# A change to a kernel

A Trainium2 kernel in raw Bass for eight cores. Each change is traced through the code before it is run; then its result is given, and at the end why.

## The inputs

From the reference program:

~~~python
D_MODEL = 1024
BATCH = 16
SEQ = 2048
DEPTH = 1
HEAD_DIM = 64
ROPE_DIM = HEAD_DIM // 4
ROPE_THETA = 500000.0
Q_BLOCK = 128
NSA_HEADS = 8
NSA_GROUPS = 2
NSA_HPG = NSA_HEADS // NSA_GROUPS
CMP_LEN = 32
CMP_STRIDE = 16
CMP_HIDDEN = 256
SLC_LEN = 64
SLC_TOPK = 8
WINDOW = 512
FORCE_BONUS = 1.0e4
DIFF_HEADS = 4
DIFF_V_DIM = 2 * HEAD_DIM
FFN_HIDDEN = ((8 * D_MODEL // 3 + 255) // 256) * 256
DEEPNORM_ALPHA = (2 * DEPTH) ** 0.25
DEEPNORM_BETA = (8 * DEPTH) ** -0.25
NEG = -1.0e30
LN_EPS = 1e-5
RMS_EPS = 1e-5
NSA_Q = NSA_HEADS * HEAD_DIM
NSA_KV = NSA_GROUPS * HEAD_DIM
DIFF_QK = DIFF_HEADS * 2 * HEAD_DIM
DIFF_V = DIFF_HEADS * DIFF_V_DIM
IN_WIDTHS = (NSA_Q, NSA_KV, NSA_KV, NSA_KV, NSA_KV, NSA_KV, NSA_KV, 3 * NSA_HEADS,
             DIFF_QK, DIFF_QK, DIFF_V, 2 * D_MODEL)
IN_IS_VALUE = (False, False, True, False, True, False, True, False, False, False, True, False)
def setup_inputs(seed: int = 0) -> dict:
    key = jax.random.key(seed)
    ks = jax.random.split(key, 20)
    D = D_MODEL
    beta = DEEPNORM_BETA
    def nrm(k, shape, scale):
        return jax.random.normal(k, shape, jnp.float32) * scale
    x = nrm(ks[0], (BATCH, SEQ, D), 1.0)
    in_keys = jax.random.split(ks[1], len(IN_WIDTHS))
    w_in = jnp.concatenate(
        [nrm(kk, (DEPTH, D, w), D ** -0.5 * (beta if is_v else 1.0))
         for kk, w, is_v in zip(in_keys, IN_WIDTHS, IN_IS_VALUE)], axis=-1)
    cmp_pe = nrm(ks[2], (DEPTH, 2, CMP_LEN, HEAD_DIM), 0.1)
    cmp_w1 = nrm(ks[3], (DEPTH, 2, CMP_LEN * HEAD_DIM, CMP_HIDDEN), (CMP_LEN * HEAD_DIM) ** -0.5)
    cmp_b1 = nrm(ks[4], (DEPTH, 2, CMP_HIDDEN), 0.01)
    cmp_w2 = nrm(ks[5], (DEPTH, 2, CMP_HIDDEN, HEAD_DIM), CMP_HIDDEN ** -0.5)
    diff_lambda = nrm(ks[6], (DEPTH, 4, HEAD_DIM), 0.1)
    diff_norm_g = 1.0 + nrm(ks[7], (DEPTH, DIFF_V_DIM), 0.01)
    w_branch_a = nrm(ks[8], (DEPTH, NSA_Q, D), NSA_Q ** -0.5 * beta)
    w_branch_b = nrm(ks[9], (DEPTH, DIFF_V, D), DIFF_V ** -0.5 * beta)
    w_o = nrm(ks[10], (DEPTH, D, D), D ** -0.5 * beta)
    ln1_g = 1.0 + nrm(ks[11], (DEPTH, D), 0.01)
    ln1_b = nrm(ks[12], (DEPTH, D), 0.01)
    w_gate_up = nrm(ks[13], (DEPTH, D, 2 * FFN_HIDDEN), D ** -0.5 * beta)
    w_down = nrm(ks[14], (DEPTH, FFN_HIDDEN, D), FFN_HIDDEN ** -0.5 * beta)
    ln2_g = 1.0 + nrm(ks[15], (DEPTH, D), 0.01)
    ln2_b = nrm(ks[16], (DEPTH, D), 0.01)
    return {"x": x, "w_in": w_in, "cmp_pe": cmp_pe, "cmp_w1": cmp_w1, "cmp_b1": cmp_b1,
            "cmp_w2": cmp_w2, "diff_lambda": diff_lambda, "diff_norm_g": diff_norm_g,
            "w_branch_a": w_branch_a, "w_branch_b": w_branch_b, "w_o": w_o,
            "ln1_g": ln1_g, "ln1_b": ln1_b, "w_gate_up": w_gate_up, "w_down": w_down,
            "ln2_g": ln2_g, "ln2_b": ln2_b}
~~~

## The kernel

This version passes the check below. Parts that the changes do not touch are left out, as marked.

~~~python
import itertools
import math
from contextlib import ExitStack
import numpy as np
import concourse.bass as bass
import concourse.mybir as mybir
from concourse.bass_utils import run_bass_kernel_spmd
F32 = mybir.dt.float32
BF16 = mybir.dt.bfloat16
AF = mybir.ActivationFunctionType
ALU = mybir.AluOpType
AX = mybir.AxisListType
SEQ = 2048
DM = 1024
NTT = 16
NQ = 4
NSEQ = 2
NCORES = 8
BIG = -30000.0
ALPHA = 2.0 ** 0.25
LAMBDA_INIT = 0.8 - 0.6 * math.exp(0.0)
LN_EPS = 1e-5
RMS_EPS = 1e-5
FFN_H = 2816
NHC = 22
OFF = {}
# ... lines 27 to 31 left out
def _rotary(bases):
    bases = list(bases)
    return [b + 8 * r + i for r in range(2) for b in bases for i in range(8)]
def _kmajor(w):
    K, N = w.shape
    return np.ascontiguousarray(w.reshape(K // 128, 128, N).transpose(1, 0, 2))
# ... lines 38 to 56 left out
    out["wo"] = _kmajor(np.asarray(inp["w_o"], np.float32)[0])
    wgu = np.asarray(inp["w_gate_up"], np.float32)[0]
    g = wgu[:, :FFN_H].reshape(DM, NHC, 128)
    u = wgu[:, FFN_H:].reshape(DM, NHC, 128)
    gu = np.concatenate([g, u], axis=2).reshape(DM, NHC * 256)
    out["wgu"] = _kmajor(gu)
    out["wdn"] = _kmajor(np.asarray(inp["w_down"], np.float32)[0])
    w1 = np.asarray(inp["cmp_w1"], np.float32)[0]
    w1r = w1.reshape(2, 16, 128, 2, 128).transpose(0, 3, 2, 1, 4)
    out["w1"] = np.ascontiguousarray(w1r.reshape(4, 128, 16, 128))
    w2 = np.asarray(inp["cmp_w2"], np.float32)[0]
    w2k = np.concatenate([w2[0], w2[0]], axis=1)
    out["w2k"] = _kmajor(w2k)
    out["w2v"] = _kmajor(w2[1])
    b1 = np.asarray(inp["cmp_b1"], np.float32)[0]
    out["b1"] = np.ascontiguousarray(b1.reshape(2, 2, 128).transpose(2, 0, 1).reshape(128, 4))
    pe = np.asarray(inp["cmp_pe"], np.float32)[0]
    pet = pe.reshape(2, 2, 8, 2, 64).transpose(3, 4, 0, 2, 1)
    out["pet"] = np.ascontiguousarray(pet.reshape(128, 32))
    dl = np.asarray(inp["diff_lambda"], np.float32)[0].reshape(1, 256)
    out["dl"] = np.ascontiguousarray(np.broadcast_to(dl, (128, 256)))
    out["ng"] = np.ascontiguousarray(np.asarray(inp["diff_norm_g"], np.float32)[0].reshape(128, 1))
    for n in ("ln1_g", "ln1_b", "ln2_g", "ln2_b"):
        v = np.asarray(inp[n], np.float32)[0].reshape(1, DM)
        out[n] = np.ascontiguousarray(np.broadcast_to(v, (128, DM)))
    out.update(make_consts())
    return out
_CONSTS = None
def make_consts():
    global _CONSTS
    if _CONSTS is not None:
        return _CONSTS
    c = {}
    c["ident"] = np.eye(128, dtype=np.float32)
    c["ones"] = np.ones((128, 128), np.float32)
    half = 8
    inv = (500000.0 ** (-(np.arange(half, dtype=np.float32) * 2.0 / 16.0))).astype(np.float32)
    ang = np.arange(SEQ, dtype=np.float32)[:, None] * inv[None, :]
    cos = np.cos(ang).astype(np.float32).T
    sin = np.sin(ang).astype(np.float32).T
    rc = np.tile(cos, (16, 1))
    rs = np.concatenate([np.tile(sin, (8, 1)), -np.tile(sin, (8, 1))])
    c["ropec"] = rc
    c["ropes"] = rs
    k = np.arange(128)[:, None]
    q = np.arange(128)[None, :]
    tri = np.zeros((128, 256), np.float32)
    tri[:, 0:128] = np.where(k <= q, 0.0, BIG)
    tri[:, 128:256] = np.where(q < k, 0.0, BIG)
    c["tri"] = tri
    e = np.zeros((32, SEQ), np.float32)
    e[np.arange(SEQ) // 64, np.arange(SEQ)] = 1.0
    c["efull"] = e
    ov = np.zeros((128, 33), np.float32)
    cs = np.arange(127)[:, None] * 16
    ss = np.arange(32)[None, :] * 64
    ovl = np.clip(np.minimum(cs + 32, ss + 64) - np.maximum(cs, ss), 0, None).astype(np.float32) / 32.0
    ov[:127, :32] = ovl
    ov[:127, 32] = 1.0
    c["ovaug"] = ov
    valid = np.zeros((128, 16, 32), np.float32)
    addc = np.zeros((128, 16, 32), np.float32)
    for n in range(16):
        tt = n * 128 + np.arange(128)
        tb = (tt // 64)[:, None]
        j = np.arange(32)[None, :]
        v = j <= tb
        f = (j == 0) | (j == tb) | (j == tb - 1)
        valid[:, n, :] = v
        addc[:, n, :] = np.where(v, np.where(f, 1.0e4, 0.0), -1.0)
    c["selvalid"] = valid.reshape(128, 512)
    c["seladdc"] = addc.reshape(128, 512)
    _CONSTS = c
    return c
IN_SHAPES = {
    "x": [NSEQ * SEQ, DM],
    "wn": [128, 8, 10 * 128], "wnv": [128, 8, 280],
    "wd": [128, 8, 10 * 128], "wdv": [128, 8, 512], "wgm": [128, 8, 2048],
    "wa": [128, 4, 1024], "wb": [128, 4, 1024], "wo": [128, 8, 1024],
    "wgu": [128, 8, NHC * 256], "wdn": [128, NHC, 1024],
    "w1": [4, 128, 16, 128], "w2k": [128, 2, 128], "w2v": [128, 2, 64], "b1": [128, 4], "pet": [128, 32],
    "dl": [128, 256], "ng": [128, 1],
    "ln1_g": [128, DM], "ln1_b": [128, DM], "ln2_g": [128, DM], "ln2_b": [128, DM],
    "ident": [128, 128], "ones": [128, 128], "ropec": [128, SEQ], "ropes": [128, SEQ], "tri": [128, 256],
    "efull": [32, SEQ], "ovaug": [128, 33], "selvalid": [128, 512],
    "seladdc": [128, 512],
}
KB = 1024
BASE = 16512
SHARED = {
    "npp": "proj projV cmp1 cmp2", "nap": "nqk npv selT yT",
    "dpp": "dproj dprojV", "dap": "dqk dpv dyT gate", "mgp": "gm0 gm1 bra brb", "wop": "wo hpose",
    "ffp": "ffg ffu dn", "npa": "un_a gt xh sgm",
    "daa": "dexp gth", "dap_p": "dmask dsa dsd gfix", "lnp": "lnr lng_p", "mga": "sg0 sg1", "woa": "hbf h1T lnsq lnx",
    "npv": "un_v nrot hb x2 gT", "nav": "nsm cev wev sev nsel maskv ybf ya",
    "dpa": "dun_a vd_a", "dpv": "dun_v drot vd_v", "dav": "dsm dfree dss dy yb", "mgv": "mt0 mt1 mtd", "lnv": "zt lnstat lnh z2 AT",
    "xf0": "xf0 xz0", "xf1": "xf1 xz1", "xf2": "xf2 xz2", "w0": "wbuf0 dwbuf0", "w1": "wbuf1 dwbuf1",
    "w2": "wbuf2 dwbuf2", "w3": "wbuf3 dwbuf3",
    "ln_g": "lng flng", "ln_b": "lnb flnb",
}
SEM_OF = {signal: sem for sem, signals in SHARED.items() for signal in signals.split()}
class Marks:
    def __init__(self, nc, es, known):
        self.nc, self.es, self.known = nc, es, known
        self.sems, self.count, self.values = {}, {}, {}
    def sem(self, signal):
        name = SEM_OF.get(signal, signal)
        if name not in self.sems:
            self.sems[name] = self.es.enter_context(self.nc.semaphore("s_" + name))
            self.count[name] = 0
        return self.sems[name]
    def tick(self, name, point, by=1):
        sem, of = self.sem(name), SEM_OF.get(name, name)
        self.count[of] += by
        self.values[name, point] = self.count[of]
        return sem, by
    def land(self, name, point):
        return self.tick(name, point, 16)
    def at(self, name, point):
        return self.sem(name), self.known.get((name, point), 1)
def build_nc():
    first = bass.Bass("TRN2", target_bir_lowering=False)
    with ExitStack() as es:
        known = emit(first, es, {})
    nc = bass.Bass("TRN2", target_bir_lowering=False)
    with ExitStack() as es:
        emit(nc, es, known)
    return nc
UNITS = [(kind, j, tg) for kind, j in [("r", 0), ("r", 1), ("c", 0), ("c", 1)] + [("q", j) for j in range(4)]
         + [("k", 0), ("k", 1)] for tg in range(4)]
FREED = {"r": ("un_v",), "q": ("un_v",), "c": ("un_v", "un_a"), "k": ("un_v", "un_a")}
NPT = 6
def head_before(k1):
    s, g, Q, hh = k1
    n = (g * NQ + Q) * 4 + hh - 1
    return s, n // 16, n // 4 % 4, n % 4
def nsa_steps(s):
    units = [(s, g, Q) for g in range(2) for Q in range(NQ)]
    out = []
    def head_banks(u, hh):
        Q = u[2]
        d = [(4 * Q + o, 128 * o, 512, "causal") for o in range(4)]
        p = [(4 * Q - 4 + o, 0, 128 * (o + 1), "old") for o in range(4)]
        if Q == 0:
            return [[("win", d[0])], [("win", d[1]), ("win", d[3])], [("win", d[2]), ("sel", d[2])],
                    [("sel", d[1]), ("sel", d[3])], [("sel", d[0])]]
        banks = [[("win", d[0])], [("win", d[1]), ("win", d[3])], [("win", d[2]), ("win", p[1])],
                 [("win", p[2]), ("win", p[0])], [("win", p[3])]]
        banks += [[("sel", (kb, 0, 512, None))] for kb in range(4 * Q)]
        return banks + [[("sel", d[0])], [("sel", d[1]), ("sel", d[3])], [("sel", d[2])]]
    def add(segs, **more):
        out.append({"segs": segs, "width": max(x[7] + x[6] - x[5] for x in segs),
                    "masked": any(x[8] for x in segs), "unit_starts": False, "selT": None, "yT": [], **more})
    def cmp_step(u, hh):
        add([("cmp", u[1], u[2], hh, 0, 0, 512, 0, "cmp", True, True)])
    for hh in range(4):
        cmp_step(units[0], hh)
    for i, u in enumerate(units):
        base = []
        for hh in range(4):
            banks = head_banks(u, hh)
            left = {kind: sum(x[0] == kind for bank in banks for x in bank) for kind in ("win", "sel")}
            full = dict(left)
            for j in range(0, len(banks), 2):
                segs = []
                for jj, bank in enumerate(banks[j:j + 2]):
                    off = 512 * jj
                    for kind, (kb, c0, c1, mask) in bank:
                        segs.append((kind, u[1], u[2], hh, kb, c0, c1, off, mask, left[kind] == full[kind],
                                     left[kind] == 1))
                        left[kind] -= 1
                        off += c1 - c0
                base.append((hh, j + 2 >= len(banks), segs))
        for j, (hh, last, segs) in enumerate(base):
            add(segs, unit=u, unit_starts=j == 0 and u[2] > 0)
            if j < 4 and i + 1 < len(units):
                cmp_step(units[i + 1], j)
        n0 = len(out) - len(base) - (4 if i + 1 < len(units) else 0)
        if i + 1 < len(units) and units[i + 1][2]:
            out[n0 + 12]["selT"] = units[i + 1]
        ends = [n for n in range(n0, len(out)) for x in out[n]["segs"] if x[0] == "sel" and x[10]]
        out[ends[1] + 3]["yT"].append((u, 0))
        if i:
            out[n0 + 2]["yT"].append((units[i - 1], 1))
    for n, st in enumerate(out):
        st["key"] = (s, n)
    return out
FF_HEAD = [(0, 0), (1, 0), (0, 1), (1, 1), (0, 2), (1, 2), (2, 0), (2, 1), (2, 2), (0, 3), (1, 3), (2, 3)]
FF_AFTER = [8, 9, 12, 13, 16, 17]
EARLY = [(3, 0), (3, 1), (0, 0), (0, 1), (1, 0), (1, 1), (2, 0), (2, 1)]
def ff_tile(half, m):
    if half:
        return m // 4, m % 4, m % 3
    jj, tg = FF_HEAD[m] if m < len(FF_HEAD) else (m // 4, m % 4)
    return jj, tg, 2 if m < 4 else (m + 1) % 3
def ff_last(half, jj):
    return FF_HEAD.index((jj, 3)) if half == 0 and jj < 3 else 4 * jj + 3
NDT = 6
def diff_steps(s):
    out = []
    ends = []
    for H in range(4):
        for Q in range(NQ):
            d = [(4 * Q + o, 128 * o) for o in range(4)]
            every = [[(kb, 0, 0, False)] for kb in range(4 * Q)]
            every += [[(*d[0], 0, True)], [(*d[1], 0, True), (*d[3], 384, True)], [(*d[2], 0, True)]]
            for i, segs in enumerate(every):
                out.append({"segs": segs, "H": H, "Q": Q, "f": H * NQ + Q, "first": i == 0, "last": i == len(every) - 1,
                            "masked": segs[0][3], "width": max(off + 512 - c0 for kb, c0, off, m in segs),
                            "rms": None, "level": None})
            ends.append(len(out) - 1)
    for f, m in enumerate(ends[:-1]):
        out[m + 8]["rms"] = f
        out[m + 6]["level"] = f
    todo, u, before = list(enumerate(ends[:-1])), 0, None
    for n, st in enumerate(out):
        if n % 3 == 0:
            slot = None
            if todo and n >= todo[0][1] + 8:
                slot = "turn", todo.pop(0)[0]
            elif u < 32:
                slot, u = ("gate", u), u + 1
            if slot:
                held, before = before, slot
        st["slot"], st["held"], st["part"] = slot, held, n % 3
    assert u == 32 and not todo
    return out
def emit(nc, es, known):
    M = Marks(nc, es, known)
    tick, land, at = M.tick, M.land, M.at
    D = {n: nc.dram_tensor(n, shp, F32, kind="ExternalInput").ap() for n, shp in IN_SHAPES.items()}
    out_d = nc.dram_tensor("out", [NSEQ * SEQ, DM], F32, kind="ExternalOutput").ap()
    pe, act, dve, pool, sp = nc.tensor, nc.scalar, nc.vector, nc.gpsimd, nc.sync
    where = {}
    def region(name, lo, hi):
        where[name] = [BASE + int(lo * KB), BASE + int(hi * KB)]
    def place(reg, name, shape, dt):
        n = 4 if dt == F32 else 2
        for d_ in shape[1:]:
            n *= d_
        off = (where[reg][0] + 63) // 64 * 64
        assert off + n <= where[reg][1], (name, off + n - where[reg][1])
        where[reg][0] = off + n
        return nc.alloc_sbuf_tensor_at(name, shape, dt, offset=off, align_bytes=64).ap()
    ps = es.enter_context(nc.psum_tensor("ps", [128, 8, 512], F32))
    def pb(i):
        return ps[:, i, :]
    def pbf(i):
        return ps[:, i, :].bitcast(BF16)
    region("const", 0, 4)
    ident = place("const", "ident", [128, 128], BF16)
    ones = place("const", "ones", [128, 128], BF16)
    tri = place("const", "tri", [128, 256], BF16)
    tiny_c = place("const", "tiny_c", [128, 1], F32)
    zero_c = place("const", "zero_c", [128, 1], F32)
    mhalf = place("const", "mhalf", [128, 4], F32)
    neglam = place("const", "neglam", [128, 1], F32)
    gcol = place("const", "gcol", [128, 1], F32)
    region("lam", 140, 144)
    dl = place("lam", "dl", [128, 256], F32)
    ng = place("lam", "ng", [128, 1], F32)
    dltmp = place("lam", "dltmp", [128, 128], F32)
    s12 = place("lam", "s12", [128, 2], F32)
    e12 = place("lam", "e12", [128, 2], F32)
    region("xT", 4, 36)
    xT = place("xT", "xT", [128, 8, SEQ], BF16)
    region("x0", 88, 100)
    region("x1", 195, 199)
    xb = [place("x1", f"xb{i}", [128, DM], BF16) for i in range(2)]
    xf = [place("x0", f"xf{i}", [128, DM], F32) for i in range(3)]
    region("y", 36, 68)
    YA = place("y", "YA", [128, 4, SEQ], BF16)
    YB = place("y", "YB", [128, 4, SEQ], BF16)
    region("nsa", 68, 144)
    Tq = [place("nsa", f"Tq{h}", [128, SEQ], BF16) for h in range(8)]
    QU = [place("nsa", f"QU{j}", [128, SEQ], BF16) for j in range(4)]
    KE = [place("nsa", f"KE{g}", [128, SEQ], BF16) for g in range(2)]
    KW = [place("nsa", f"KW{g}", [128, SEQ], BF16) for g in range(2)]
    VSW = place("nsa", "VSW", [128, NTT, 4, 66], BF16)
    GT = place("nsa", "GT", [128, NTT, 24], F32)
    kcmpL = [place("nsa", f"kcmpL{g}", [128, 128], BF16) for g in range(2)]
    kcmpH = [place("nsa", f"kcmpH{g}", [128, 128], BF16) for g in range(2)]
    VC = [place("nsa", f"VC{g}", [128, 98], BF16) for g in range(2)]
    region("rope", 175, 191)
    ropec = place("rope", "ropec", [128, SEQ], F32)
    ropes = place("rope", "ropes", [128, SEQ], F32)
    region("wbuf", 199, 207.5)
    wbuf = [place("wbuf", f"wbuf{i}", [128, 8, 128], BF16) for i in range(4)]
    region("np0", 36, 68)
    region("np1", 144, 170.5)
    w1h = [place("np0", f"w1h{i}", [128, 16, 128], BF16) for i in range(4)]
    Rr = [place("np0", f"Rr{i}", [128, SEQ], BF16) for i in range(2)]
    tmpA = [place("np0", f"tmpA{i}", [128, 512], F32) for i in range(2)]
    tmpB = [place("np0", f"tmpB{i}", [128, 512], F32) for i in range(2)]
    KC2 = [place("np1", f"KC2{i}", [128, 2, 8, 130], BF16) for i in range(2)]
    wnv = place("np1", "wnv", [128, 8, 280], BF16)
    w2k = place("np1", "w2k", [128, 2, 128], BF16)
    w2v = place("np1", "w2v", [128, 2, 64], BF16)
    b1 = place("np1", "b1", [128, 4], F32)
    hb = [place("np1", f"hb{i}", [128, 1], F32) for i in range(4)]
    gT = place("np1", "gT", [128, 4, 2, 128], BF16)
    region("np2", 191, 199)
    xh = [place("np2", f"xh{i}", [128, 256], F32) for i in range(4)]
    x2 = [place("np2", f"x2{i}", [128, 256], F32) for i in range(2)]
    sgm = [place("np2", f"sgm{i}", [128, 256], F32) for i in range(2)]
    region("sel", 170.5, 175)
    selvalid = place("sel", "selvalid", [128, 16, 32], F32)
    seladdc = place("sel", "seladdc", [128, 16, 32], F32)
    region("na1", 144, 170.5)
    PT = [place("na1", f"PT{i}", [128, 1024], BF16) for i in range(NPT)]
    ysum = [place("na1", f"ysum{i}", [128, 4, 4, 64], F32) for i in range(2)]
    ytmp = place("na1", "ytmp", [128, 4, 64], F32)
    ybf = [place("na1", f"ybf{i}", [128, 4, 128], BF16) for i in range(2)]
    d4 = [place("na1", f"d4{i}", [128, 4], F32) for i in range(2)]
    r4 = [place("na1", f"r4{i}", [128, 4], F32) for i in range(2)]
    rg4 = [place("na1", f"rg4{i}", [128, 4], F32) for i in range(2)]
    pn = place("na1", "pn", [128, 4, 32], F32)
    pri = place("na1", "pri", [128, 4, 32], F32)
    top8 = place("na1", "top8", [128, 4, 8], F32)
    nsel = place("na1", "nsel", [128, 128], BF16)
    region("dif", 68, 117)
    QD = place("dif", "QD", [128, 4, SEQ], BF16)
    KD = place("dif", "KD", [128, 4, SEQ], BF16)
    VD = place("dif", "VD", [128, NTT, 4, 130], BF16)
    region("dwb", 199, 207.5)
    dwbuf = [place("dwb", f"dwbuf{i}", [128, 8, 128], BF16) for i in range(4)]
    region("dwv", 191, 199)
    wdv = place("dwv", "wdv", [128, 8, 512], BF16)
    region("dp", 117, 140)
    dtmpA = [place("dp", f"dtmpA{i}", [128, 512], F32) for i in range(2)]
    dtmpB = [place("dp", f"dtmpB{i}", [128, 512], F32) for i in range(2)]
    dRr = [place("dp", f"dRr{i}", [128, SEQ], BF16) for i in range(2)]
    region("da", 117, 147)
    DT = [place("da", f"DT{i}", [128, 1024], BF16) for i in range(NDT)]
    ac = place("da", "ac", [128, 3, 387], F32)
# ... lines 392 to 402 left out
    MT = place("MT", "MT", [128, 8, SEQ], BF16)
# ... lines 404 to 410 left out
    WA = place("mgw", "WA", [128, 4, 1024], BF16)
    WB = place("mgw", "WB", [128, 4, 1024], BF16)
# ... lines 413 to 419 left out
    WO = place("wo1", "WO", [128, 8, 1024], BF16)
# ... lines 421 to 431 left out
    AT = place("ff0", "AT", [128, 11, SEQ], BF16)
# ... lines 433 to 435 left out
    WDN = place("ff1", "WDN", [128, 11, 1024], BF16)
# ... lines 437 to 440 left out
    def early(t):
        return gx[t][:] if t < 2 else (QD, KD)[t % 2][:, t // 2 - 1, :]
    def z(tt):
        return z2acc[:, (tt + 3) % NTT, :]
    def x_rows(s, tt):
        return D["x"][s * SEQ + tt * 128:s * SEQ + (tt + 1) * 128, :]
    def out_rows(s, tt):
        return out_d[s * SEQ + tt * 128:s * SEQ + (tt + 1) * 128, :]
    def end_stage(eng, name, s, k):
        eng.drain().then_inc(*tick("end_" + name, (s, k)))
        for other in ("pe", "act", "dve", "pool", "sp"):
            if other != name:
                eng.wait_ge(*at("end_" + other, (s, k)))
    def proj(bank, w, tg, width=128):
        for k in range(8):
            mm = pe.matmul(pb(bank)[0:width, :], lhsT=w[:, k, :], rhs=xT[:, k, tg * 512:(tg + 1) * 512],
                           start=k == 0, stop=k == 7)
        return mm
    def x_load(s, tt):
        if tt >= 3:
            sp.wait_ge(*at("xb", (s, tt - 3)))
        sp.dma_start(out=xf[tt % 3][:], in_=x_rows(s, tt)).then_inc(*land(f"xf{tt % 3}", (s, tt)))
    def x_turn(s, tt, bank):
        pe.wait_ge(*at("xb", (s, tt)))
        for k in range(8):
            mm = pe.transpose(out=pbf(bank)[:, k * 128:(k + 1) * 128], in_=xb[tt % 2][:, k * 128:(k + 1) * 128],
                              identity=ident[:])
        mm.then_inc(*tick("xpose", (s, tt)))
    def x_cast(s, tt):
        act.wait_ge(*at(f"xf{tt % 3}", (s, tt)))
        if tt >= 2:
            act.wait_ge(*at("xpose", (s, tt - 2)))
        act.copy(out=xb[tt % 2][:], in_=xf[tt % 3][:]).then_inc(*tick("xb", (s, tt)))
    def x_keep(eng, s, tt, bank):
        eng.wait_ge(*at("xpose", (s, tt)))
        to, got = xT[:, :, tt * 128:(tt + 1) * 128], pbf(bank).rearrange("p (k t) -> p k t", k=8)
        if eng is act:
            act.copy(out=to, in_=got).then_inc(*tick("xT_a", (s, tt)))
        else:
            dve.tensor_copy(out=to, in_=got).then_inc(*tick("xT", (s, tt)))
    def pe_x(s):
        for tt in range(NTT):
            if tt >= 8:
                pe.wait_ge(*at("xT", (s, tt - 8)))
            x_turn(s, tt, tt % 8)
        end_stage(pe, "pe", s, "x")
    def act_x(s):
        for tt in range(NTT):
            x_cast(s, tt)
        end_stage(act, "act", s, "x")
    def dve_x(s):
        for tt in range(NTT):
            x_keep(dve, s, tt, tt % 8)
        end_stage(dve, "dve", s, "x")
    def pool_x(s):
        for u in range(4):
            np_weights(s, u)
        end_stage(pool, "pool", s, "x")
    def sp_x(s):
        for tt in range(NTT):
            x_load(s, tt)
        end_stage(sp, "sp", s, "x")
    def np_weights(s, u):
        if u >= 4:
            pool.wait_ge(*at("proj", (s, 4 * (u - 4) + 3)))
        pool.dma_start(out=wbuf[u % 4][:], in_=D["wn"][:, :, u * 128:(u + 1) * 128],
                       max_dma_last_dim=2048).then_inc(*land(f"wbuf{u % 4}", (s, u)))
    def rotate(s, stage, n, p_, cs, a_, b_, to, done):
        key = (s, stage, n)
        sig = "nrot" if stage == "np" else "drot"
        dve.tensor_tensor(out=a_[:], in0=p_, in1=ropec[:, cs], op=ALU.mult)
        dve.tensor_tensor(out=b_[0:64, :], in0=p_[64:128, :], in1=ropes[64:128, cs], op=ALU.mult)
        dve.tensor_tensor(out=b_[64:128, :], in0=p_[0:64, :], in1=ropes[0:64, cs], op=ALU.mult).then_inc(*tick(sig, key))
        dve.wait_ge(*at(sig, key))
        dve.tensor_tensor(out=to[:, cs], in0=a_[:], in1=b_[:], op=ALU.add).then_inc(*tick(done, (s, n)))
# ... lines 516 to 564 left out
    def np_copies(eng, copy, who, s, n):
        kind, j, tg = UNITS[n]
        g = 0 if eng is act else 1
        rows, p_, t0 = slice(64 * g, 64 * g + 64), pb(n % 8), tg * 512
        eng.wait_ge(*at("proj", (s, n)))
        if kind == "c":
            each = p_[rows, :].rearrange("p (c q two) -> p q two c", q=8, two=2)
            to = KC2[j][:, g, :, 32 * tg:32 * tg + 32]
            copy(out=to[0:64], in_=each[:, :, 0, :])
            copy(out=to[64:128], in_=each[:, :, 1, :]).then_inc(*tick(who, (s, n)))
        else:
            copy(out=(KE, KW)[j][g][0:64, t0:t0 + 512], in_=p_[rows, :]).then_inc(*tick(who, (s, n)))
# ... lines 577 to 628 left out
        def gate(it):
            dve.wait_ge(*at("sgm", (s, it)))
            dve.tensor_tensor(out=gT[:, it].rearrange("p g j -> p (g j)"), in0=xh[it][:], in1=sgm[it % 2][:],
                              op=ALU.mult).then_inc(*tick("gT", (s, it)))
# ... lines 633 to 710 left out
    def pe_na(s):
# ... lines 712 to 729 left out
        def values(n):
            st = steps[n]
            pe.wait_ge(*at("nmask" if st["masked"] else "nexp", (s, n)))
            for kind, g, Q, hh, kb, c0, c1, off, mask, opens, closes in st["segs"]:
                k1 = (s, g, Q, hh)
                if opens and k1 != (s, 0, 0, 0):
                    pe.wait_ge(*at({"cmp": "cev", "win": "wev", "sel": "sev"}[kind], head_before(k1)))
                for c in range(c0, c1, 128):
# ... lines 738 to 741 left out
                    else:
                        acc, v0 = (5, 2) if kind == "win" else (4, 0)
                        mm = pe.matmul(pb(acc)[:, 65 * qb:65 * qb + 65], lhsT=p_, rhs=VSW[:, kb, v0 + g, 0:65],
                                       start=opens and c == c0, stop=closes and c + 128 == c1, skip_group_check=True)
            mm.then_inc(*tick("npv", (s, n)))
        turned = []
        def turns(st):
            if st["selT"] is not None:
                u = st["selT"]
                pe.wait_ge(*at("nsel", u))
                if turned:
                    pe.wait_ge(*at(*turned[-1]))
                turned.append(("maskv", u))
                for i in range(4):
                    mm = pe.transpose(out=pbf(7)[0:32, 512 + i * 128:512 + (i + 1) * 128], in_=nsel[:, i * 32:(i + 1) * 32],
                                      identity=ident[:])
                mm.then_inc(*tick("selT", u))
            for u, pair in st["yT"]:
                turn_y(u, pair)
        def turn_y(u, pair):
            pe.wait_ge(*at("ybf", (*u, 2 * pair + 1)))
            if turned:
                pe.wait_ge(*at(*turned[-1]))
            turned.append(("ya", (*u, pair)))
            for qb in range(4):
                mm = pe.transpose(out=pbf(7)[:, qb * 128:(qb + 1) * 128], in_=ybf[pair][:, qb, :], identity=ident[:])
            mm.then_inc(*tick("yT", (*u, pair)))
        pe.wait_ge(*at("ov0", s))
        pe.wait_ge(*at("ov1", s))
        for n in range(len(steps) + 3):
            if n < len(steps):
                scores(n)
            if n >= 3:
# ... lines 775 to 778 left out
    def act_na(s):
        steps = nsa_steps(s)
        for n, st in enumerate(steps):
            b = 2 * (n % 2)
            act.wait_ge(*at("nqk", (s, n)))
            if n >= NPT:
                act.wait_ge(*at("npv", (s, n - NPT)))
            act.activation(out=PT[n % NPT][:, 0:st["width"]],
                           in_=ps[:, b:b + 2, :].rearrange("p a b -> p (a b)")[:, 0:st["width"]], func=AF.Exp,
                           scale=0.125).then_inc(*tick("nexp", (s, n)))
        end_stage(act, "act", s, "na")
    def pool_na(s):
# ... lines 791 to 794 left out
        for n, st in enumerate(steps):
# ... lines 796 to 798 left out
            for kind, g, Q, hh, kb, c0, c1, off, mask, opens, closes in st["segs"]:
                if mask == "cmp":
                    p_ = PT[n % NPT][:, off:off + 512]
                    af = pool.affine_select(out=p_, in_=p_, pattern=[[1, 512]], compare_op=ALU.is_ge, fill=0.0,
                                            base=Q * 512 - 31, channel_multiplier=-16)
                elif mask == "causal":
                    p_ = PT[n % NPT][:, off:off + 128]
                    af = pool.affine_select(out=p_, in_=p_, pattern=[[1, 128]], compare_op=ALU.is_ge, fill=0.0, base=0,
                                            channel_multiplier=-1)
                elif mask == "old":
                    p_ = PT[n % NPT][:, off + c1 - c0 - 128:off + c1 - c0]
                    af = pool.affine_select(out=p_, in_=p_, pattern=[[-1, 128]], compare_op=ALU.is_gt, fill=0.0, base=0,
                                            channel_multiplier=1)
            af.then_inc(*tick("nmask", (s, n)))
        end_stage(pool, "pool", s, "na")
    def dve_na(s):
# ... lines 815 to 818 left out
        def scale_of(k1, branch, den, i):
            s_, g, Q, hh = k1
            col = g * 12 + hh * 3 + branch
            dve.reciprocal(out=r4[i][:], in_=den).then_inc(*tick("nsm", (k1, branch, 0)))
            dve.wait_ge(*at("nsm", (k1, branch, 0)))
            dve.tensor_tensor(out=rg4[i][:], in0=r4[i][:], in1=GT[:, 4 * Q:4 * Q + 4, col], op=ALU.mult).then_inc(
                *tick("nsm", (k1, branch, 1)))
            dve.wait_ge(*at("nsm", (k1, branch, 1)))
            return rg4[i][:].unsqueeze(2).broadcast_to([128, 4, 64])
        def close_cmp(k1):
# ... lines 829 to 839 left out
            dve.tensor_tensor(out=ysum[Q % 2][:, hh], in0=acc[:, :, 0:64], in1=sc, op=ALU.mult).then_inc(*tick("cev", k1))
            if Q and hh:
                dve.wait_ge(*at("nsm", (k1, "p")))
                dve.tensor_tensor(out=pri[:], in0=pri[:], in1=pn[:], op=ALU.add).then_inc(*tick("nsm", (k1, "s")))
# ... lines 844 to 861 left out
        def masks(u):
            s_, g, Q = u
            cs = slice(Q * 512, (Q + 1) * 512)
            dve.wait_ge(*at("selT", u))
            for hh in range(4):
                mk = dve.tensor_copy(out=Tq[g * 4 + hh][64:96, cs], in_=pbf(7)[0:32, 512:1024])
            mk.then_inc(*tick("maskv", u))
        def close_win(k1):
            s_, g, Q, hh = k1
            acc = pb(5)[:, 0:260].rearrange("p (q e) -> p q e", e=65)
            sc = scale_of(k1, 2, acc[:, :, 64], next(turn) % 2)
            dve.tensor_tensor(out=ytmp[:], in0=acc[:, :, 0:64], in1=sc, op=ALU.mult).then_inc(*tick("wev", k1))
            dve.wait_ge(*at("wev", k1))
            dve.tensor_tensor(out=ysum[Q % 2][:, hh], in0=ysum[Q % 2][:, hh], in1=ytmp[:], op=ALU.add).then_inc(
                *tick("nsm", (k1, "w")))
            dve.wait_ge(*at("nsm", (k1, "w")))
        def close_sel(k1):
            s_, g, Q, hh = k1
            acc = pb(4)[:, 0:260].rearrange("p (q e) -> p q e", e=65)
            sc = scale_of(k1, 1, acc[:, :, 64], next(turn) % 2)
            dve.tensor_tensor(out=ytmp[:], in0=acc[:, :, 0:64], in1=sc, op=ALU.mult).then_inc(*tick("sev", k1))
            dve.wait_ge(*at("sev", k1))
            dve.tensor_tensor(out=ybf[hh // 2][:, :, hh % 2 * 64:hh % 2 * 64 + 64], in0=ysum[Q % 2][:, hh], in1=ytmp[:],
                              op=ALU.add).then_inc(*tick("ybf", k1))
        def keep_y(u, pair):
            s_, g, Q = u
            dve.wait_ge(*at("yT", (*u, pair)))
            dve.tensor_copy(out=YA[:, 2 * g + pair, Q * 512:(Q + 1) * 512], in_=pbf(7)[:, 0:512]).then_inc(
                *tick("ya", (*u, pair)))
        for n, st in enumerate(steps):
            if st["selT"] is not None:
                masks(st["selT"])
            for u, pair in st["yT"]:
                keep_y(u, pair)
            for kind, g, Q, hh, kb, c0, c1, off, mask, opens, closes in st["segs"]:
# ... lines 897 to 900 left out
                if kind == "cmp":
                    close_cmp(k1)
                    if Q and hh == 3:
                        choose((s, g, Q))
                elif kind == "win":
# ... lines 906 to 910 left out
    def sp_na(s):
        end_stage(sp, "sp", s, "na")
    def gate_weights(s, t):
        m, half = EARLY[t] if t < 8 else (t // 2, t % 2)
        c0 = (8 * half + m) * 128
        pool.dma_start(out=mwbuf[t % 4][:], in_=D["wgm"][:, :, c0:c0 + 128], max_dma_last_dim=2048).then_inc(
            *land(f"mwbuf{t % 4}", (s, t)))
    def dp_weights(s, u):
        if u >= 4:
            pool.wait_ge(*at("dproj", (s, 4 * (u - 4) + 3)))
        pool.dma_start(out=dwbuf[u % 4][:], in_=D["wd"][:, :, u * 128:(u + 1) * 128],
                       max_dma_last_dim=2048).then_inc(*land(f"dwbuf{u % 4}", (s, u)))
    def dp_taker(n):
        return "dun_v" if n < 8 or n % 2 else "dun_a"
    def pe_dp(s):
        for n in range(40):
# ... lines 927 to 942 left out
    def dp_copy(eng, copy, s, n):
        j, tg = n // 4 - 2, n % 4
        eng.wait_ge(*at("dproj", (s, n)))
        copy(out=(QD if j < 4 else KD)[:, j % 4, tg * 512:(tg + 1) * 512], in_=pb(n % 8)).then_inc(*tick(dp_taker(n), (s, n)))
    def act_dp(s):
        for n in range(8, 40, 2):
            dp_copy(act, act.copy, s, n)
        for tt in range(1, NTT, 2):
            act.wait_ge(*at("dprojV", (s, tt)))
            act.copy(out=VD[:, tt, :, 0:128], in_=pb(tt % 8).rearrange("p (h e) -> p h e", h=4)).then_inc(
                *tick("vd_a", (s, tt)))
        end_stage(act, "act", s, "dp")
# ... lines 955 to 967 left out
    def pool_dp(s):
        for u in range(4, 10):
            dp_weights(s, u)
        pool.wait_ge(*at("dun_v", (s, 7)))
        for t in range(2):
            gate_weights(s, t)
        end_stage(pool, "pool", s, "dp")
# ... lines 975 to 987 left out
    def pe_da(s):
        steps = diff_steps(s)
        def scores(n):
            st = steps[n]
            b = 2 * (n % 2)
            if n >= 2:
                pe.wait_ge(*at("dexp", (s, n - 2)))
            H, Q = st["H"], st["Q"]
            for kb, c0, off, causal in st["segs"]:
                for c in range(2):
                    rows = slice(64 * c, 64 * c + 64)
                    mm = pe.matmul(pb(b + c)[:, off:off + 512 - c0], lhsT=KD[rows, H, kb * 128:(kb + 1) * 128],
                                   rhs=QD[rows, H, Q * 512 + c0:Q * 512 + 512], start=True, stop=True)
            mm.then_inc(*tick("dqk", (s, n)))
        def values(n):
# ... lines 1003 to 1005 left out
            for j, (kb, c0, off, causal) in enumerate(st["segs"]):
                for i in range(8):
                    c, qb = i // 4, i % 4
                    if 128 * qb < c0:
                        continue
                    if st["first"] and f and i % 3 == 0:
                        pe.wait_ge(*at("dfree", (s, f - 1, i // 3)))
                    p0 = 512 * c + off + 128 * qb - c0
                    mm = pe.matmul(pb(4 + i // 3)[:, i % 3 * 129:i % 3 * 129 + 129], lhsT=DT[n % NDT][:, p0:p0 + 128],
                                   rhs=VD[:, kb, st["H"], 0:129], start=st["first"] and i % 3 == 0,
                                   stop=kb == 4 * st["Q"] + qb, skip_group_check=True)
            mm.then_inc(*tick("dpv", (s, n)))
        def gate(st):
            u, part = st["slot"][1], st["part"]
            t, tg = u // 4, u % 4
            if part == 0:
                if tg == 0:
                    pe.wait_ge(*at(f"mwbuf{t % 4}", (s, t)))
                seventh(st)
            for k in range(3 * part, min(3 * part + 3, 8)):
                mm = pe.matmul(pb(7), lhsT=mwbuf[t % 4][:, k, :], rhs=xT[:, k, tg * 512:(tg + 1) * 512], start=k == 0,
                               stop=k == 7)
            if part == 2:
                mm.then_inc(*tick("gate", (s, u)))
        def seventh(st):
            if st["held"]:
                kind, i = st["held"]
                pe.wait_ge(*at("yb" if kind == "turn" else "gth", (s, i)))
        def turn(f):
            pe.wait_ge(*at("dy", (s, f)))
            for qb in range(4):
                mm = pe.transpose(out=pbf(7)[:, qb * 128:(qb + 1) * 128], in_=ydb[f % 2][:, qb, :], identity=ident[:])
            mm.then_inc(*tick("dyT", (s, f)))
        for n in range(len(steps) + 3):
            kind = None
            if n < len(steps):
                scores(n)
                st = steps[n]
                kind = st["slot"][0] if st["slot"] else None
                if kind == "turn" and st["part"] == 0:
                    seventh(st)
                    turn(st["slot"][1])
                if kind == "gate" and st["part"] == 2:
                    gate(st)
            if n >= 3:
                values(n - 3)
            if kind == "gate" and st["part"] < 2:
                gate(st)
        return turn
    def act_da(s):
        steps = diff_steps(s)
        for n, st in enumerate(steps):
# ... lines 1058 to 1062 left out
            act.activation(out=DT[n % NDT][:].rearrange("p (c q) -> p c q", c=2)[:, :, 0:w], in_=ps[:, b:b + 2, 0:w],
                           func=AF.Exp, scale=0.125).then_inc(*tick("dexp", (s, n)))
            if st["part"] == 2 and st["slot"] and st["slot"][0] == "gate":
                u = st["slot"][1]
                act.wait_ge(*at("gate", (s, u)))
# ... lines 1068 to 1070 left out
    def pool_da(s):
# ... lines 1072 to 1079 left out
        def root(f):
            pool.wait_ge(*at("dss", (s, f)))
            if f >= 3:
                pool.wait_ge(*at("dy", (s, f - 3)))
            pool.tensor_scalar(out=rst4[f % 3][:], in0=ss4[f % 2][:], scalar1=128.0 * RMS_EPS, scalar2=None,
                               op0=ALU.add).then_inc(*tick("dsa", (s, f)))
            pool.wait_ge(*at("dsa", (s, f)))
            pool.tensor_tensor(out=rst4[f % 3][:], in0=rst4[f % 3][:], in1=mhalf[:], op=ALU.pow).then_inc(
                *tick("dsd", (s, f)))
        def gate(u):
            t, tg = u // 4, u % 4
            if t >= 2 and u % 8 == 0:
                pool.wait_ge(*at("dqk", (s, 36 * (t // 2) - 1)))
            pool.wait_ge(*at("gth", (s, u)))
            pool.tensor_scalar(out=early(t)[:, tg * 512:(tg + 1) * 512], in0=gth[u % 2][:], scalar1=0.5, scalar2=0.5,
                               op0=ALU.mult, op1=ALU.add).then_inc(*tick("gfix", (s, u)))
            if tg == 3:
                gate_weights(s, t + 4)
        for n, st in enumerate(steps):
            if st["rms"] is not None:
                root(st["rms"])
            if n and steps[n - 1]["part"] == 2 and steps[n - 1]["slot"] and steps[n - 1]["slot"][0] == "gate":
                gate(steps[n - 1]["slot"][1])
            if not st["masked"]:
                continue
            pool.wait_ge(*at("dexp", (s, n)))
            for kb, c0, off, causal in st["segs"]:
                p_ = DT[n % NDT][:].rearrange("p (c q) -> p c q", c=2)[:, :, off:off + 128]
                af = pool.affine_select(out=p_, in_=p_, pattern=[[0, 2], [1, 128]], compare_op=ALU.is_ge, fill=0.0,
                                        base=0, channel_multiplier=-1)
            af.then_inc(*tick("dmask", (s, n)))
        root(15)
        if steps[-1]["slot"] and steps[-1]["slot"][0] == "gate":
            gate(steps[-1]["slot"][1])
    def dve_da(s):
# ... lines 1115 to 1144 left out
        def level(f):
            dve.wait_ge(*at("dsd", (s, f)))
            if f >= 2:
                dve.wait_ge(*at("dyT", (s, f - 2)))
            dve.tensor_tensor(out=ydb[f % 2][:], in0=od[f % 3][:], in1=rst4[f % 3][:].unsqueeze(2).broadcast_to([128, 4, 128]),
                              op=ALU.mult).then_inc(*tick("dy", (s, f)))
            dve.wait_ge(*at("dy", (s, f)))
        def keep(f):
            H, Q = f // NQ, f % NQ
            dve.wait_ge(*at("dyT", (s, f)))
            dve.tensor_scalar(out=YB[:, H, Q * 512:(Q + 1) * 512], in0=pbf(7)[:, 0:512], scalar1=gcol[:, 0:1], scalar2=None,
                              op0=ALU.mult).then_inc(*tick("yb", (s, f)))
        for n, st in enumerate(steps):
            if st["level"] is not None:
                level(st["level"])
            if st["part"] == 0 and st["slot"] and st["slot"][0] == "turn":
                keep(st["slot"][1])
            if st["last"]:
# ... lines 1163 to 1165 left out
    def sp_da(s):
        sp.dma_start(out=lng[:], in_=D["ln1_g"]).then_inc(*land("lng", s))
# ... lines 1168 to 1203 left out
    def act_mg(s):
        for n in range(1, 32, 2):
            i = n // 2 % 2
            act.wait_ge(*at("gm0", (s, n)))
            if n >= 4:
                act.wait_ge(*at("mt1", (s, n - 4)))
            act.activation(out=sg0[i][:], in_=pb(0), func=AF.Sigmoid).then_inc(*tick("sg0", (s, n)))
            act.wait_ge(*at("gm1", (s, n)))
            act.activation(out=sg1[i][:], in_=pb(1), func=AF.Sigmoid).then_inc(*tick("sg1", (s, n)))
    def dve_mg(s):
        for n in range(32):
# ... lines 1215 to 1220 left out
            else:
                t = EARLY.index((m, 0))
                gates = [early(t)[:, cs], early(t + 1)[:, cs]]
                dve.wait_ge(*at("gfix", (s, 4 * t + 7)))
# ... lines 1225 to 1234 left out
    def pool_mg(s):
        for t in range(12, 16):
            pool.wait_ge(*at(f"gm{t % 2}", (s, 8 * (t // 2 - 6) + 7)))
            gate_weights(s, t)
        pool.wait_ge(*at("mt1", (s, 30)))
        for j in range(3):
            ff_weights(s, j)
    def z_load(s, tt):
        if tt >= 8:
            sp.wait_ge(*at("zt", (s, tt - 8)))
        sp.dma_start(out=z(tt), in_=x_rows(s, tt)).then_inc(*land(f"xz{tt % 8}", (s, tt)))
    def sp_mg(s):
        sp.wait_ge(*at("yb", (s, 15)))
        for tt in range(8):
            z_load(s, tt)
    def ln_stats(z, st6_, mv_, key):
        dve.bn_stats(out=st6_[:, 0, :], in_=z[:, 0:512])
        dve.bn_stats(out=st6_[:, 1, :], in_=z[:, 512:1024]).then_inc(*tick("lnstat", (*key, 0)))
        dve.wait_ge(*at("lnstat", (*key, 0)))
        dve.bn_aggr(out=mv_[:], in_=st6_[:]).then_inc(*tick("lnstat", (*key, 1)))
    def ln_centre(z_, mv_, key):
        act.wait_ge(*at("lnstat", (*key, 1)))
        act.activation(out=z_, in_=z_, func=AF.Identity, bias=mv_[:, 0:1], scale=-1.0).then_inc(*tick("lnx", key))
    def ln_root(mv_, rstd_, key):
        pool.wait_ge(*at("lnstat", (*key, 1)))
        pool.tensor_scalar(out=rstd_[:, 0:1], in0=mv_[:, 1:2], scalar1=LN_EPS, scalar2=None, op0=ALU.add).then_inc(
            *tick("lnr", (*key, "e")))
        pool.wait_ge(*at("lnr", (*key, "e")))
        pool.tensor_tensor(out=rstd_[:, 0:1], in0=rstd_[:, 0:1], in1=mhalf[:, 0:1], op=ALU.pow).then_inc(
            *tick("lnr", (*key, 0)))
    def ln_gain(z_, g_, key):
        pool.wait_ge(*at("lnx", key))
        pool.tensor_tensor(out=z_, in0=z_, in1=g_[:], op=ALU.mult).then_inc(*tick("lng_p", key))
    def ln_shift(z_, rstd_, b_, key):
        dve.wait_ge(*at("lng_p", key))
        dve.wait_ge(*at("lnr", (*key, 0)))
        dve.scalar_tensor_tensor(out=z_, in0=z_, scalar=rstd_[:, 0:1], in1=b_[:], op0=ALU.mult, op1=ALU.subtract,
                                 reverse1=True).then_inc(*tick("lnh", key))
    def pe_wo(s):
        def turn(t_):
            i = t_ % 2
            pe.wait_ge(*at("hbf", (s, t_)))
            if t_ >= 2:
                pe.wait_ge(*at("h1T", (s, t_ - 2)))
            for k in range(8):
                mm = pe.transpose(out=pbf(6 + i)[:, k * 128:(k + 1) * 128], in_=hbf[i][:, k * 128:(k + 1) * 128],
                                  identity=ident[:])
            mm.then_inc(*tick("hpose", (s, t_)))
        for tt in range(NTT + 2):
# ... lines 1284 to 1300 left out
            if tt in FF_AFTER:
                pe_ff_tile(s, 0, FF_AFTER.index(tt))
        pe_ff_tile(s, 0, len(FF_AFTER))
        turn(NTT - 1)
    def act_wo(s):
        for tt in range(NTT + 3):
# ... lines 1307 to 1315 left out
            if tt == NTT + 2:
                act_ff_tile(s, 0, len(FF_AFTER))
            if tt >= 3:
                t_ = tt - 3
# ... lines 1320 to 1322 left out
            if tt in FF_AFTER:
                act_ff_tile(s, 0, FF_AFTER.index(tt))
    def dve_wo(s):
        for tt in range(NTT + 2):
# ... lines 1327 to 1340 left out
            if tt in FF_AFTER:
                dve_ff_tile(s, 0, FF_AFTER.index(tt))
    def pool_wo(s):
        pool.wait_ge(*at("lng", s))
        for tt in range(NTT):
            ln_root(mv[tt % 4], rstd[tt % 4], (s, "wo", tt))
            ln_gain(z(tt), lng, (s, "wo", tt))
    def sp_wo(s):
        sp.wait_ge(*at("brb", (s, 31)))
        sp.dma_start(out=lnb[:], in_=D["ln1_b"]).then_inc(*land("lnb", s))
        for tt in range(8, NTT):
            if tt == 13:
                sp.wait_ge(*at("mtd", (s, 31)))
            z_load(s, tt)
    def ff_weights(s, j):
        if j >= 3:
            half, jj = divmod(j - 3, 11)
            pool.wait_ge(*at("ffu", (s, half, ff_last(half, jj))))
        pool.dma_start(out=wgub[j % 3][:], in_=D["wgu"][:, :, j * 256:(j + 1) * 256],
                       max_dma_last_dim=2048).then_inc(*land(f"wgub{j % 3}", (s, j)))
    def pe_ff_tile(s, half, m):
        jj, tg, pair = ff_tile(half, m)
        j, b, cs = 11 * half + jj, 2 * pair, slice(tg * 512, (tg + 1) * 512)
        before = {1: 0, 2: 1, 3: 2, 4: 3}.get(m, m - 3) if half == 0 else m - 3
        if tg == 0:
            pe.wait_ge(*at(f"wgub{j % 3}", (s, j)))
        if half == 0 and m < len(FF_HEAD):
            pe.wait_ge(*at("h1T", (s, 4 * tg + 3)))
        if half and m < 3:
            pe.wait_ge(*at("z2", (s, 0, 12 + m)))
        elif half == 0 and m in (5, 6):
            pe.wait_ge(*at("zt", (s, 9 + m)))
        elif before >= 0:
# ... lines 1374 to 1376 left out
        mm.then_inc(*tick("ffg", (s, half, m)))
        if before >= 0 and not (half == 0 and m in (5, 6)):
            pe.wait_ge(*at("AT", (s, half, before)))
        for k in range(8):
            mm = pe.matmul(pb(b + 1), lhsT=wgub[j % 3][:, k, 128:256], rhs=h1T[:, k, cs], start=k == 0, stop=k == 7)
        mm.then_inc(*tick("ffu", (s, half, m)))
    def pe_ff(s):
        def next_x(t_):
            if t_ >= 2:
                pe.wait_ge(*at("xT_a", (s + 1, t_ - 2)))
            else:
                pe.wait_ge(*at("z2", (s, 0, NTT - 1)))
            x_turn(s + 1, t_, 6 + t_ % 2)
        for half in range(2):
            for m in range(0 if half else len(FF_AFTER) + 1, 44):
                pe_ff_tile(s, half, m)
            pe.wait_ge(*at("wdn", (s, half, 10)))
            ring = 4 - half
            for tt in range(NTT):
# ... lines 1396 to 1406 left out
                mm.then_inc(*tick("dn", (s, half, tt)))
                if half and s + 1 < NSEQ and tt >= 1:
                    next_x(tt - 1)
        if s + 1 < NSEQ:
            next_x(NTT - 1)
        end_stage(pe, "pe", s, "ff")
    def act_ff_tile(s, half, m):
        b = 2 * ff_tile(half, m)[2]
        act.wait_ge(*at("ffg", (s, half, m)))
        if m >= 2:
            act.wait_ge(*at("AT", (s, half, m - 2)))
        act.activation(out=sgt[m % 2][:], in_=pb(b), func=AF.Silu).then_inc(*tick("sgt", (s, half, m)))
    def act_ff(s):
        for half in range(2):
            for m in range(0 if half else len(FF_AFTER) + 1, 44):
                act_ff_tile(s, half, m)
        for tt in range(NTT + 2):
# ... lines 1424 to 1433 left out
    def dve_ff_tile(s, half, m):
        jj, tg, pair = ff_tile(half, m)
        dve.wait_ge(*at("sgt", (s, half, m)))
        dve.wait_ge(*at("ffu", (s, half, m)))
        if half:
            dve.wait_ge(*at("dn", (s, 0, 4 * tg + 3)))
        dve.tensor_tensor(out=AT[:, jj, tg * 512:(tg + 1) * 512], in0=pb(2 * pair + 1), in1=sgt[m % 2][:],
                          op=ALU.mult).then_inc(*tick("AT", (s, half, m)))
    def dve_ff(s):
        for half in range(2):
            for m in range(0 if half else len(FF_AFTER), 44):
                dve_ff_tile(s, half, m)
            for tt in range(NTT):
# ... lines 1447 to 1464 left out
    def pool_ff(s):
        for half in range(2):
            for jj in range(11):
                if half or jj >= 3:
                    ff_weights(s, 11 * half + jj)
                if jj == 2:
# ... lines 1471 to 1593 left out
_NC_CACHE = {}
# ... lines 1595 to 1609 left out
~~~

## The check

Each version is built for the chip and then run in the instruction-level simulator with its race detector on. The run must end, and the outputs must be finite and agree with the reference within bounds. A version can fail by a data race, a semaphore race, a deadlock, NaN or inf, wrong values, a read of memory that it has not written, or a refusal by the build. The simulator fills memory that was never written with NaN and refuses most reads of bytes that still belong to an earlier tile.

## Change 1, to the kernel above

~~~diff
--- before.py
+++ after.py
@@ -209,10 +209,8 @@
                     "masked": any(x[8] for x in segs), "unit_starts": False, "selT": None, "yT": [], **more})
     def cmp_step(u, hh):
         add([("cmp", u[1], u[2], hh, 0, 0, 512, 0, "cmp", True, True)])
-    for hh in range(4):
-        cmp_step(units[0], hh)
     for i, u in enumerate(units):
-        base = []
+        base, n0 = [], len(out)
         for hh in range(4):
             banks = head_banks(u, hh)
             left = {kind: sum(x[0] == kind for bank in banks for x in bank) for kind in ("win", "sel")}
@@ -227,13 +225,15 @@
                         left[kind] -= 1
                         off += c1 - c0
                 base.append((hh, j + 2 >= len(banks), segs))
+        after = [3, 4, 5, 6] if i == 0 else [0, 2, 4, 6] if len(base) == 12 else [0, 3, 6, 9]
         for j, (hh, last, segs) in enumerate(base):
+            if i == 0 and j < 4:
+                cmp_step(u, j)
             add(segs, unit=u, unit_starts=j == 0 and u[2] > 0)
-            if j < 4 and i + 1 < len(units):
-                cmp_step(units[i + 1], j)
-        n0 = len(out) - len(base) - (4 if i + 1 < len(units) else 0)
+            if j in after and i + 1 < len(units):
+                cmp_step(units[i + 1], after.index(j))
         if i + 1 < len(units) and units[i + 1][2]:
-            out[n0 + 12]["selT"] = units[i + 1]
+            out[n0 + (16 if i == 0 or len(base) > 12 else 12)]["selT"] = units[i + 1]
         ends = [n for n in range(n0, len(out)) for x in out[n]["segs"] if x[0] == "sel" and x[10]]
         out[ends[1] + 3]["yT"].append((u, 0))
         if i:
~~~

### Trace

1. Hunks in order.
   - Hunk 1 drops the four up-front `cmp_step(units[0], hh)` calls and sets `n0 = len(out)` before the unit's steps are added.
   - Hunk 2a adds `after`, the base positions behind which the next unit's cmp steps go, and for `i == 0` puts `cmp_step(u, j)` before base steps 0 to 3.
   - Hunk 2b removes the computed `n0`, and moves `selT` to `n0 + 16` for the first unit and for long units (12 otherwise).
   - Touched indirectly: the order of steps on all engines, PT slots (`n % 6`), score banks 0-3, accumulators in banks 4 and 5 and the cmp one, turn bank 7, `ysum`, `nsel`, Tq rows 64-95, and the semaphores `nap`, `nav`, `nexp`, `nmask`.

2. Step lists by hand. Q=0 has 5 banks per head, so 3 steps per head and 12 base steps. Q=1 has 12 banks: 24 steps. Q=2 has 16 banks: 32. Q=3 has 20: 40.
   - Unit 0: c0 0, b0 1, c1 2, b1 3, c2 4, b2 5, c3 6, b3 7, next0 8, b4 9, next1 10, b5 11, next2 12, b6 13, next3 14, b7 15, and b8 to b11 at 16 to 19.
   - Unit 4 (12 steps, relative to `n0`): b0 0, next0 1, b1 2, b2 3, next1 4, b3 5, b4 6, next2 7, b5 8, b6 9, next3 10, b7 to b11 at 11 to 15.
   - Long units: next0 1, next1 5, next2 9, next3 13.
   - Every unit except the last emits four next-unit cmp steps, so none is lost or doubled. The last unit is guarded by `i + 1 < len(units)`.

3. Is `ysum` written before it is read in unit 0? `close_cmp` writes `ysum[0][:, hh]` and `close_win` adds to it. For head 0, cmp is step 0 and win d2 closes in b1, step 3. Head 1 has cmp at 2 and win closing at b4, step 9. Head 2 has cmp at 4, head 3 at 6, and their base steps start at b6 and b9. The write is always earlier in DVE order.
   Same-engine order still needs a wait, since the Trainium skill says that the Vector engine's DRAIN does not make a read-after-write safe. `close_win` waits on `wev` before it reads `ysum`. `cev` and `wev` share `nav`, which counts DVE increments in issue order, so that value already includes the `cev` increment. Ordered.

4. Does a next-unit cmp overwrite a live `ysum`? The slot is `Q % 2`. Unit 0 uses slot 0 while unit 1's cmp writes slot 1. At 3 to 4, Q=3 uses slot 1 and Q=0 writes slot 0, last read by unit 2. Unit 4's next (Q=1) writes slot 1, whose last reader, unit 3, has ended on DVE. Different slots throughout.

5. Accumulator reuse. `values` waits for `cev`, `wev` or `sev` at `head_before(k1)` when a head opens. Cmp steps keep global head order, so each `cev` needed comes from an earlier step: head 1 at step 2 needs step 0; next0 at step 8 needs step 6. The sole skip is `(s, 0, 0, 0)`, now used by cmp at step 0, win at step 1 and sel at step 3, each the first use of its accumulator in the stage. Moving cmp between a head's win steps puts no foreign `start` in banks 4 or 5: `(5, 2) if kind == "win" else (4, 0)` is not the cmp branch. The cmp branch's lines are left out, but cmp steps already fell within heads in the passing order.

6. Can the mask turn precede the choice? `choose` runs on DVE after cmp head 3 of the next unit. Unit 0: choice at 14, `selT` at 16. Unit 4: 10 and 12. Units 1, 2, 5, 6: 13 and 16. Old gap: 7 to 12. The margin is now 2 or 3 steps, so where PE calls `turns` matters.
   If `turns(steps[n])` ran at iteration n, `values(n - 2)` would still be unissued, and PE would wait for `nsel` for ever. The call lies in the four unseen lines or in `scores`. In `scores(n)` it cannot stand, because `yT` at `ends[1] + 3` would wait for `ybf` before `values(n - 3)`, and the base would hang.
   The four lines must also turn the last unit's pair 1, which no step carries, and end the stage; `values(n - 3)` and `turns(steps[n - 3])` fill the other two. A guarded `steps[n]` call would need a fifth line. On that reading `values(n - 2)` is already issued in the previous iteration, and DVE reaches `choose` without needing anything later from PE. No cycle, though the call itself is not printed.

7. Does the mask come before the next unit scores? Unit 0: the turn comes at PE iteration 19, and unit 1's first score is step 20. Unit 4: turn in iteration `n0 + 15`, first score at `n0 + 16`. DVE reaches `masks` at the marked step, needing only closes and turns up to the step before, whose matmuls and transposes are issued. Long units have at least 28 steps with the mark at 16. `unit_starts` is still set for Q > 0; its wait is in the left-out part of `scores`, untouched.

8. Bank 7 and `ybf`. Unit 0's head 1 sel closes at b5, step 11, so pair 0 turns at 14, then `selT` at 16. Unit 4: close at 8, pair 0 at 11, `selT` at 12. Unit 1: `selT` 16, close at b11 = 15, pair 0 at 18. PE's `turned` chain waits for the previous DVE evacuation before each new transpose, and DVE walks the same step order with `masks` before `keep_y`, as PE does within a step. At step 14 of unit 0 DVE does `keep_y`, needing `yT` from `turns(14)`, then `choose`; PE asks for `nsel` only at 16. For `n0` of unit 0 (formerly 4, now 0), `ends` takes only `sel` segments, so the cmp steps included do not shift the list. `out[n0 + 2]` for `i > 0` is the same rule as before, and pair 1's last close is at `n0 - 1`.

9. `nsel` and scratch. `masks` for unit i+1 waits for `selT` in DVE order before unit i+2's `choose` writes `nsel` again, so its PE read is over. `pri` and `pn` belong to cmp and `choose`; the win and sel closes in between use `ytmp`, `r4` and `rg4`, alternated per call by `next(turn)`, with `nav` waits between uses.

10. Semaphore values and PT. `known` is refilled by the first emission, so every wait follows the new order; `nap` is ticked by PE only and `nav` by DVE only. PT slots are guarded by `npv` at `n - 6`, score banks by the exp two steps back, and a masked step waits for its own `nmask`. All use list positions, not step kinds, in the printed lines.

11. Weighing: no fault is found. The riskiest access is the PE transpose of `nsel`, now 2 steps after the choice, closed by `pe.wait_ge(*at("nsel", u))` with the lagged turn; a hang would be the failure if the unseen call were not lagged. The forecast is that the version passes.

Verdict before the run: it passes the check (chance of passing: 88 in 100).

### Result

The version passed the check. It also gave the right result on a Trainium2 chip.

## Why change 1 passed

A near version deadlocked:

~~~text
DeadlockException: Deadlock detected!
simulate(): machine quiescent with 5 timeline(s) still parked — deadlock:
  Core 0: DVE waits for PE, PE waits for DVE.
  Core 0: DVE is stuck at I-24387 (EventSemaphore, just before kernel.py:832): s_nap (Sem129) is 10 and must be >= 11. PE I-1064 (Matmult, kernel.py:741) would add 1, but comes 4 instructions after I-1060, where PE is stuck; 1025 more instructions would add to it.
  Core 0: PE is stuck at I-1060 (EventSemaphore, just before kernel.py:741): s_nav (Sem132) is 8 and must be >= 70. DVE I-24388 (TensorScalarPtr, kernel.py:832) would add 1, but comes 1 instruction after I-24387, where DVE is stuck; 947 more instructions would add to it.
[cut]
~~~

From that version to this one:

~~~diff
--- before.py
+++ after.py
@@ -226,8 +226,8 @@
                         off += c1 - c0
                 base.append((hh, j + 2 >= len(banks), segs))
-        after = [1, 3, 5, 7] if i == 0 else [0, 2, 4, 6] if len(base) == 12 else [0, 3, 6, 9]
+        after = [3, 4, 5, 6] if i == 0 else [0, 2, 4, 6] if len(base) == 12 else [0, 3, 6, 9]
         for j, (hh, last, segs) in enumerate(base):
-            if i == 0 and j % 3 == 0:
-                cmp_step(u, hh)
+            if i == 0 and j < 4:
+                cmp_step(u, j)
             add(segs, unit=u, unit_starts=j == 0 and u[2] > 0)
             if j in after and i + 1 < len(units):
~~~

The easiest break is the order of the cmp steps. `values` makes each opening head wait: `pe.wait_ge(*at({"cmp": "cev", ...}[kind], head_before(k1)))`. `head_before` counts heads globally, so unit 1's first cmp waits for `cev` of unit 0's head 3. PE and DVE both walk the one step list, so that step must come earlier in it. This rule comes from the code.

Here `if i == 0 and j < 4: cmp_step(u, j)` puts unit 0's cmp heads at steps 0, 2, 4 and 6, and `[3, 4, 5, 6]` puts unit 1's first cmp at step 8.

The near version used `j % 3 == 0` and `[1, 3, 5, 7]`. Unit 1's first cmp was then step 3 and unit 0's head 3 cmp step 16. The message fits: in PE iteration 6, seven `nqk` and three `npv` make `s_nap` 10, so the count it lacks, 11, is `npv` of step 3. PE is parked before the matmul with `s_nav` at 8, needing 70, a count that DVE reaches only much later. DVE waits for that same `npv`, just before line 832, which falls in the left-out lines 829 to 839 of `close_cmp`.

The kernel before the change was protected by its four `cmp_step(units[0], hh)` calls up front.

The trace in hindsight. The forecast was right. Step 5 decided it: "Cmp steps keep global head order", with "next0 at step 8 needs step 6". Those positions recount correctly.

Step 6 has one false phrase: "`values(n - 2)` is already issued in the previous iteration". With the lag it assumes, the turn of step n runs in iteration n + 3 and `values(n - 2)` in iteration n + 1, two iterations earlier.

Steps 6 and 7 place the call to `turns` by a guess at four left-out lines. Step 10's score-bank guard and step 9's account of `choose` also rest on unseen lines. Step 9's "alternated per call" holds for `r4` and `rg4` only: `ytmp` is a single buffer, kept safe by the `nav` waits. The pass settles that the mask turn neither hangs nor races in this order, though not where the call stands. The stated chip result separately shows right values there.

To carry over. When steps of a shared PE and DVE list are reordered and each head waits for the head before it in a fixed numbering, check that every kind of step still appears in that numbering, across unit boundaries too.
